# A change to a kernel

A Trainium2 kernel in Tile. Each change is traced through the code before it is run; then its result is given, and at the end why.

## The inputs

From the reference program:

~~~python
D_MODEL = 1024
BATCH = 1
SEQ = 128
DEPTH = 2
DEC_BATCH = 1
DEC_SEQ = 512
PAST_LEN = 128
GRID_W = 64
EPS = 1e-6
CHUNK = 64
SHORT_CONV = 3
N_EVEN = (DEPTH + 1) // 2
N_ODD = DEPTH // 2
HY_W = D_MODEL // 2
HY_ORDER = 2
HY_EMB = 33
HY_BANDS = (HY_EMB - 1) // 2
HY_FILTER_HIDDEN = 64
HY_TARGET = 1e-2
HY_FAST = 0.3
HY_SLOW = 1.5
M_HEADS = 4
M_DH = (D_MODEL // 2) // M_HEADS
M_W = M_HEADS * M_DH
EV_CONV = 3 * HY_W + 2 * M_W
EV_PROJ = EV_CONV + 2 * M_W + 4 * M_HEADS
EV_OUT_IN = HY_W + M_W
SSD_INNER = 2 * D_MODEL
SSD_HEADDIM = 64
SSD_HEADS = SSD_INNER // SSD_HEADDIM
SSD_GROUPS = 8
SSD_HPG = SSD_HEADS // SSD_GROUPS
SSD_STATE = 128
SSD_CONV_DIM = SSD_INNER + 2 * SSD_GROUPS * SSD_STATE
OD_PROJ = SSD_INNER + SSD_CONV_DIM + 2 * SSD_HEADS
FFN_HIDDEN = -(-8 * D_MODEL // (3 * 256)) * 256
kernel_name = "hybrid_hyena_mlstm_ssd_prefix_diffusion_step"
~~~

The reference program's inputs, by name, type and shape:

~~~text
x_prompt: float32 [1, 128, 1024]
x_sample: float32 [1, 512, 1024]
state_mlstm_C: float32 [1, 1, 2, 4, 128, 128]
state_mlstm_n: float32 [1, 1, 2, 4, 128]
state_mlstm_m: float32 [1, 1, 2, 4]
state_ssd: float32 [1, 1, 2, 32, 64, 128]
c: float32 [1, 1024]
c_ctx: float32 [1024]
mod_w: float32 [2, 1024, 6144]
mod_b: float32 [2, 6144]
norm1_g: float32 [2, 1024]
norm2_g: float32 [2, 1024]
ffn_w1: float32 [2, 1024, 2816]
ffn_w3: float32 [2, 1024, 2816]
ffn_w2: float32 [2, 2816, 1024]
final_g: float32 [1024]
ev_in_w: float32 [1, 1024, 3600]
ev_conv_w: float32 [1, 3, 2560]
ev_conv_b: float32 [1, 2560]
hy_w1: float32 [1, 33, 64]
hy_b1: float32 [1, 64]
hy_w2: float32 [1, 64, 64]
hy_b2: float32 [1, 64]
hy_w3: float32 [1, 64, 2048]
hy_freq: float32 [1, 64]
hy_bias: float32 [1, 2, 512]
m_gate_b: float32 [1, 16]
m_norm_g: float32 [1, 512]
ev_out_w: float32 [1, 1024, 1024]
od_in_w: float32 [1, 1024, 6208]
od_conv_w: float32 [1, 3, 4096]
od_conv_b: float32 [1, 4096]
ssd_dt_bias: float32 [1, 2, 32]
ssd_A_log: float32 [1, 2, 32]
ssd_D: float32 [1, 32]
ssd_norm_g: float32 [1, 2048]
od_out_w: float32 [1, 2048, 1024]
~~~

## The kernel

This version passes the check below. Parts that the changes do not touch are left out, as marked.

~~~python
from contextlib import nullcontext
import numpy as np
import concourse.bass as bass
import concourse.tile as tile
from concourse import mybir
F32 = mybir.dt.float32
F32R = mybir.dt.float32r
BF16 = mybir.dt.bfloat16
AF = mybir.ActivationFunctionType
ALU = mybir.AluOpType
T = 640
NC = 128
TA = 384
SEGS = ((0, 128), (128, 384), (384, 640))
GRP = ((0, 384), (384, 640))
CLS = ((0, 128, 0), (128, 640, 1))
LAG = 3
HT = 1
# ... lines 19 to 34 stand in the diff
NF = 7
NR = 8
PS = dict(mm=4, aux=3, md=1)
PM = dict(mm=3, aux=5)
HB = 10
# ... lines 40 to 42 left out
PD = "md"
PI = "md"
# ... lines 45 to 57 left out
def units(tiles):
# ... lines 59 to 68 left out
def layout(P):
    P = {k: np.asarray(v) for k, v in P.items()}
    A = {}
# ... lines 72 to 81 left out
    modb = np.repeat(P["mod_b"].reshape(2, 6, 8, 128).transpose(3, 0, 1, 2)[..., None], 2, -1)
    g = np.stack([P["norm1_g"][0], P["norm2_g"][0], P["norm1_g"][1], P["norm2_g"][1], P["final_g"]])
    ng = np.repeat(g.reshape(5, 8, 128).transpose(2, 0, 1)[..., None], 2, -1)
# ... lines 85 to 140 left out
    A["evw"] = units(np.concatenate([weight_tiles(wg), wt[16:20], wt[12:16], wo, wt[EV_ORDER]], 0))
# ... lines 142 to 236 left out
    A.update(selq=selq, selv=selv, onq=onq, onv=onv, dmask=dm, ind=ind, gm=gm)
class Kern:
    def __init__(self, tc, I, O):
        self.tc, self.nc, self.I, self.O = tc, tc.nc, I, O
    def build(self):
        tc = self.tc
        with tc.tile_pool(name="const", bufs=1) as cp, \
             tc.tile_pool(name="w", bufs=1) as wp, \
             tc.tile_pool(name="hbuf", bufs=1) as hp, \
             tc.tile_pool(name="tmp", bufs=1) as tp, \
             tc.tile_pool(name="dram", bufs=1, space=bass.MemoryType.DRAM) as dp:
# ... lines 248 to 250 left out
            rp = tc.tile_pool(name="root", bufs=1, side="right", reuse_waits="tile")
# ... lines 252 to 254 left out
            with self.psum("o", mm=3, aux=3, md=2):
                last = self.odd()
# ... lines 257 to 263 left out
    class PsumPhase:
        def __init__(self, k, name):
            self.k, self.pool = k, k.tc.tile_pool(name="ps" + name, bufs=1, space=bass.MemoryType.PSUM,
# ... lines 267 to 271 left out
    def tick(self, n=1):
        for _ in range(n):
            while self.bg:
                try:
                    next(self.bg[0])
# ... lines 277 to 282 left out
    def even(self):
        nc, tc, I = self.nc, self.tc, self.I
        right = dict(bufs=1, side="right", reuse_waits="tile")
        cvp = tc.tile_pool(name="cv", bufs=1, reuse_waits="tile")
        self.cv = cvp.__enter__()
        with tc.tile_pool(name="mat", **right) as matp:
            with tc.tile_pool(name="qkv", **right) as vp:
# ... lines 290 to 314 stand in the diff
                    self.tick(99)
                    self.settle()
                with self.psum("m", **PM), tc.tile_pool(name="ml", **right) as mp:
                    self.mlstm(mp)
                    self.z = [None] * 4
                    self.hyena_in(get, range(HB), "mm")
                    self.tick(99)
            with self.psum("h", fw=4, iv=3, md=1), tc.tile_pool(name="hy", **right) as yp:
# ... lines 323 to 328 left out
                self.get = self.stream(I["evow"], NE)
                n, m, Y = 0, HB, {}
                for i, step in enumerate(HS.split()):
                    if i == MD:
                        self.bg.append(self.mod(1, HM, yp, 2))
                    if step[0] == "h":
                        self.hyena_in(get, range(m, m + int(step[1])), "iv")
                        m += int(step[1])
                    elif step[0] == "x":
# ... lines 338 to 346 left out
                    else:
                        o, half = int(step[1]), int(step[2])
# ... lines 349 to 386 left out
    def load_mats(self, p, after=None):
        nc, I = self.nc, self.I
        if after is not None:
# ... lines 390 to 397 left out
    def load_inv(self, p, m, after=None):
        nc, I = self.nc, self.I
        if after is not None:
            nc.gpsimd.tensor_copy(m[:, :, 0, 0:1], after.unsqueeze(1).to_broadcast([128, 8, 1]))
# ... lines 402 to 405 left out
        self.invc = p.tile([128, 2, 2, 132], F32R, name="invc")
        nc.gpsimd.dma_start(self.invc, I["invc"])
        self.fix = p.tile([128, 258], F32R, name="fix")
        nc.gpsimd.dma_start(self.fix, I["fix"])
# ... lines 410 to 419 stand in the diff
        c2 = float(np.float32(2 * np.pi - c1))
# ... lines 421 to 427 stand in the diff
        nc.gpsimd.tensor_copy(c[:, 0:1], after)
        nc.sync.dma_start(c, self.I["hyc"])
        self.fl = dict(delta=c[:, 0:512], negt=c[:, 512:524], sgn=c[:, 524:525])
        w = p.tile([128, 2048], F32R, name="hyw3")
        for i in range(4):
            cs = slice(512 * i, 512 * i + 512)
            r = self.t(p, (128, 512), ("kw0", "kw1", "ksum", "win")[i])
            nc.gpsimd.tensor_copy(r[:, 0:1], after)
            nc.sync.dma_start(r, self.I["hyw3"][:, cs])
            nc.scalar.activation(w[:, cs], r, AF.Copy)
            nc.vector.tensor_tensor(w[64:128, cs], r[64:128], w[64:128, cs].bitcast(F32), op=ALU.subtract)
        self.fl["hyw3"] = w
    def sines(self, p, a, b):
        nc = self.nc
        w2, hv = b[:, 0:64], b[:, 64:67]
        fb = p.tile([64, 2], F32, name="hyfb")
        nc.vector.tensor_scalar(fb, hv[:, 1:3], hv[:, 0:1], None, op0=ALU.mult)
        h2, h2l = (p.tile([128, 1536], F32R, name=n) for n in ("h2", "h2l"))
# ... lines 446 to 460 stand in the diff
            cs = slice(512 * i, 512 * i + 512)
# ... lines 462 to 469 stand in the diff
        self.kd = self.dp.tile([2, 4, 128, 2, 512], F32, name="kd")
        self.kdc = self.dp.tile([2, 2, 128, 512], F32, name="kdc")
        tt, pool, add, sub = nc.vector.tensor_tensor, nc.gpsimd.tensor_tensor, ALU.add, ALU.subtract
        fl = lambda v: v.rearrange("p a b -> p (a b)")
        for o, half in [(o, h) for o in range(2) for h in range(2)]:
            acc = self.t(p, (128, 2, 256), "kacc", 1)
            parts_ = []
            for ut in range(2):
                s, d = self.windowed(p, h2, o, half, [F * 256 + ut * 128 for F in range(4)],
                                     [F * 2 + ut for F in range(4)], acc, ut == 0)
                f = self.t(p, (128, 4, 256), "kb", 6)
# ... lines 481 to 484 left out
                H = self.t(p, (128, 4, 256), "kb", 6, F32R)
                L = self.t(p, (128, 4, 256), "kb", 6, F32R)
                self.split(fl(f), fl(H), fl(L))
                parts_.append((H, L))
                yield
            self.hy_norm(acc, 0, o, half, 128)
            for q in range(4):
                ps = self.ps("aux")
                for f in range(2):
                    for ut in range(2):
                        H, L = parts_[ut]
                        mh, ml = (self.fwd[q, s][:, ut, 128 * f:128 * f + 128] for s in range(2))
                        o_ = ps[:, 256 * f:256 * f + 256]
# ... lines 498 to 511 left out
            H = self.t(p, (128, 2, 256), "kb", 6, F32R)
            L = self.t(p, (128, 2, 256), "kb", 6, F32R)
            self.split(fl(f), fl(H), fl(L))
            ps = self.ps("aux")
            for q in range(2):
                o_ = ps[:, 256 * q:256 * q + 256]
# ... lines 518 to 525 left out
    def windowed(self, p, h2, o, half, c0, tcol, acc, first):
# ... lines 527 to 529 left out
        for j in range(2):
            win = self.t(p, (128, 2, 256), "win", 1)
            ps = self.ps("aux")
            for i in range(2):
                F = 2 * j + i
                nc.scalar.activation(win[:, i], f_["delta"][:, 256 * half:256 * half + 256], AF.Exp,
                                     scale=f_["negt"][:, tcol[F]:tcol[F] + 1])
                w = j * 1024 + o * 512 + 256 * half
                o_, cs, ws = ps[:, 256 * i:256 * i + 256], slice(c0[F], c0[F] + 128), slice(w, w + 256)
# ... lines 539 to 554 left out
        ps = self.ps("aux")
# ... lines 556 to 561 left out
    def shifts(self, pool, p, scale=1.0, bias=0.0):
# ... lines 563 to 565 left out
    def conv(self, p, y, w, raw=None):
        nc = self.nc
        U = self.U[self.nconv % len(self.U)]
        self.nconv += 1
        src = ((1, 0, p[0][:, 0:128]), (130, 128, p[0][:, 128:384]), (386, 384, p[1][:, 0:256]))
# ... lines 571 to 583 left out
    def hy_forward(self, p, half, o):
        nc = self.nc
        fl = lambda v: v.rearrange("p a b -> p (a b)")
        pa, pd, pc = self.ps("fw"), self.ps("fw"), self.ps("fw")
# ... lines 588 to 605 left out
        src = {"a": (aH, aL), "d": (dH, dL)}
        Y = {}
        for par in range(2):
            C, S = self.ps("fw"), self.ps("fw")
            for ps, q, (H, L) in ((C, 2 * par, src["ad"[par]]), (S, 2 * par + 1, src["da"[par]])):
                for f in range(2):
                    o_ = ps[:, 256 * f:256 * f + 256]
# ... lines 613 to 621 left out
            if half:
                slots = [self.hb(x, 2 * par + i, 512) for i in range(2) for x in "HL"]
            else:
                slots = [self.t(p, (128, 512), f"Y{par}{i}", 1, F32R) for i in range(4)]
            Y["re", par], Y["im", par] = slots[0:2], slots[2:4]
            self.spectral(p, C, S, kC, kS, 512, 256 if par == 0 else 0, slots)
        C = self.ps("fw")
        for q in range(2):
            o_ = C[:, 256 * q:256 * q + 256]
# ... lines 631 to 636 left out
        slots = [self.t(p, (128, 256), f"Yc{i}", 2, F32R) for i in range(4)]
# ... lines 638 to 640 left out
    def hy_inverse(self, p, half, o, Y):
        nc = self.nc
        for ci in range(2):
            ct = 2 * half + ci
            cs = slice(128 * ci, 128 * ci + 128)
            z, gate = self.z[ct], self.t(p, (128, 641), "gate", 1)
            nc.sync.dma_start(gate, self.cvd[4 * (o + 1) + ct])
            pv, pvc = (self.hnorm[:, s, o, ct:ct + 1] for s in range(2))
            U, V = self.ps("iv"), self.ps("iv")
# ... lines 650 to 661 left out
            for q, nm in enumerate(("re", "im")):
                H, L = Y[nm, 2]
                nc.tensor.matmul(Uc[:, 0:132], H[:, cs], self.invc[:, 0, q], start=q == 0, stop=False)
                nc.tensor.matmul(Uc[:, 0:132], L[:, cs], self.invc[:, 0, q], start=False, stop=False)
                nc.tensor.matmul(Uc[:, 0:132], H[:, cs], self.invc[:, 1, q], start=False, stop=q == 1)
            us = self.t(p, (128, 390), "us", 1)
            nc.scalar.activation(us[:, 0:258], U[:, 0:258], AF.Copy, scale=pv)
            nc.scalar.activation(us[:, 258:390], Uc[:, 0:132], AF.Copy, scale=pvc)
            y = self.t(p, (128, 641), "hyy", 1)
            stt, add, sub = nc.vector.scalar_tensor_tensor, ALU.add, ALU.subtract
# ... lines 672 to 678 left out
            nc.gpsimd.tensor_tensor(z, z, gate, op=ALU.mult)
    def spectral(self, p, C, S, kC, kS, n, fix, out):
# ... lines 681 to 684 left out
        nc.vector.tensor_tensor(t2, S, kS, op=ALU.mult)
        nc.vector.tensor_tensor(t3, C, kS, op=ALU.mult)
        nc.vector.tensor_tensor(t4, S, kC, op=ALU.mult)
        nc.gpsimd.tensor_tensor(t3, t3, t4, op=ALU.add)
        if fix:
            nc.vector.tensor_tensor(t3[0:1, 0:fix], t1[0:1, 0:fix], t2[0:1, 0:fix], op=ALU.add)
# ... lines 691 to 704 stand in the diff
        self.mlstm_gates(p, G1)
        for b in range(8):
            if b == 4:
                self.values(p)
                self.q4 = self.t(p, (128, 4, T), "q4")
            y = self.t(self.cv, (128, 641), "stage", 2)
            self.conv(self.block(get, (1 + b) * 8, self.hH, self.hL) if b else pk, y, self.evcw[:, (16 + b if b < 4 else 8 + b)])
            if b == WB:
                self.mlstm_weights(p)
            o = (self.k4 if b < 4 else self.q4)[:, b % 4]
            for s, e, q in ((0, 128, 0), (128, 640, 1)):
                nc.scalar.activation(o[:, s:e], y[:, s + q:e + q], AF.Tanh)
                nc.vector.scalar_tensor_tensor(o[:, s:e], o[:, s:e], 1.0, y[:, s + q:e + q],
                                               op0=ALU.add, op1=ALU.mult)
            next(self.filt, None)
        for h in range(4):
            pr = self.block(get, (9 + h) * 8, self.hH, self.hL)
            y = self.t(self.cv, (128, 641), "stage", 2)
            for g, (s, e) in enumerate(GRP):
                nc.scalar.activation(y[:, s:e], pr[g], AF.Tanh, scale=0.5)
            nc.vector.tensor_scalar(y[:, 0:T], y[:, 0:T], 1.0, self.mng[:, h:h + 1], op0=ALU.add, op1=ALU.mult)
            nc.scalar.dma_start(self.od[h], y[:, 0:640])
            next(self.filt, None)
    def values(self, p):
        nc, I = self.nc, self.I
        self.v4 = [p.tile([128, 4, 129], F32, name=f"v4{c}") for c in range(5)]
        for half in range(2):
            w = [self.unit_split(I["wv"][half, ku]) for ku in range(2)]
            for t in range(5):
# ... lines 734 to 736 left out
                for k in range(8):
                    h, l = (v[:, (k % 4) * 256:(k % 4) * 256 + 256] for v in w[k // 4])
                    nc.tensor.matmul(ps, self.hH[k][:, ts], h, start=k == 0, stop=False)
                    nc.tensor.matmul(ps, self.hL[k][:, ts], h, start=False, stop=False)
                    nc.tensor.matmul(ps, self.hH[k][:, ts], l, start=False, stop=k == 7)
                nc.scalar.activation(self.v4[t][:, 2 * half:2 * half + 2, 0:128],
                                     ps.rearrange("p (h e) -> p h e", h=2), AF.Copy)
                if t % 2 == 0:
                    next(self.filt, None)
# ... lines 746 to 757 left out
            nc.vector.scalar_tensor_tensor(q, q, c[k], x, op0=ALU.add, op1=ALU.mult)
        nc.vector.scalar_tensor_tensor(q, q, c[0], s, op0=ALU.add, op1=ALU.mult)
        return q
    def mlstm_gates(self, p, G1):
        nc, I = self.nc, self.I
        stt = nc.vector.scalar_tensor_tensor
        w = self.t(p, (128, 4, T), "q4")
        c = p.tile([128, 7], F32, name="mlc")
        nc.sync.dma_start(c, I["mlc"])
        m0c, d0, sel = c[:, 0:1], c[:, 1:5], c[:, 5:7]
        mrst, LF, B, u = (w[0:64, i] for i in range(4))
        nc.sync.dma_start(mrst, I["mrst"][0:64])
        e, *l1 = (w[64:128, i] for i in range(4))
        nc.scalar.activation(e, G1[64:128], AF.Abs)
        nc.scalar.activation(e, e, AF.Exp, scale=-1.0)
        l1 = self.log1p(l1, e)
        stt(LF, G1[64:128], 0.0, l1, op0=ALU.min, op1=ALU.subtract)
        MM = self.t(p, (128, T), "rb")
# ... lines 776 to 781 left out
        for d, r in ((0, slice(0, 4)), (1, slice(32, 36))):
# ... lines 783 to 787 left out
        nc.vector.tensor_tensor(u, G1[0:64], B, op=ALU.subtract)
        nc.vector.tensor_tensor(MN[64:128], B, M, op=ALU.subtract)
# ... lines 790 to 814 left out
    def mlstm_weights(self, p):
        nc, I = self.nc, self.I
# ... lines 817 to 833 left out
        nc.scalar.activation(em, pm[:, 0:320].rearrange("p (c d x) -> p c d x", d=2, x=32)[:, :, :, 0:4], AF.Exp,
                             scale=-1.0)
        self.ml = M, MN, MP, UL, sel, wa, em
    def mlstm(self, p):
        nc, I = self.nc, self.I
        stt = nc.vector.scalar_tensor_tensor
        k4, q4, v4 = self.k4, self.q4, self.v4
# ... lines 841 to 845 left out
        fr = self.t(p, (128, T), "xm")
# ... lines 847 to 868 left out
            ps = self.ps("aux")
# ... lines 870 to 874 left out
        C = {}
# ... lines 876 to 887 left out
                ps = self.ps("aux")
# ... lines 889 to 910 left out
            ps = self.ps("aux")
# ... lines 912 to 914 left out
        later, self.hs = [], []
        for c in range(5):
# ... lines 917 to 921 left out
                g = self.ps("aux")
                nc.tensor.matmul(g, UR[d][:, cs], t.rearrange("p h t -> p (h t)"), start=True, stop=src is XR)
                return g
            S = self.ps("aux")
# ... lines 926 to 928 left out
            for d in range(2):
# ... lines 930 to 932 left out
                W = self.t(p, (128, 512), "r", NR)
# ... lines 934 to 937 left out
                if c:
                    g = exponents(XR, d)
                    W = self.t(p, (128, 512), "r", NR)
# ... lines 941 to 949 left out
                    ps = self.ps("aux")
# ... lines 951 to 971 left out
    def odd(self):
        nc, tc, I = self.nc, self.tc, self.I
        right = dict(bufs=1, side="right", reuse_waits="tile")
# ... lines 975 to 978 left out
        with tc.tile_pool(name="yz", **right) as zp:
# ... lines 980 to 983 left out
            with tc.tile_pool(name="gate", **right) as self.gp:
                with tc.tile_pool(name="ssd", **right) as sp:
# ... lines 986 to 992 left out
    def od_out(self, acc, ng, gates):
        nc, tc, I = self.nc, self.tc, self.I
        right = dict(bufs=1, side="right", reuse_waits="tile")
        g1 = self.modA[1, 2]
        with tc.tile_pool(name="yk", **right) as kp, tc.tile_pool(name="nrmo", **right) as self.nq:
# ... lines 998 to 1031 left out
    def open_x(self, src):
        self.xp = self.tc.tile_pool(name="xres", bufs=1, reuse_waits="tile")
# ... lines 1034 to 1037 left out
    def load_x(self, src, after=None):
# ... lines 1039 to 1042 left out
    def ssd(self, p, acc):
        nc, I = self.nc, self.I
        stt = nc.vector.scalar_tensor_tensor
        get = self.stream(I["odw"], NPL)
# ... lines 1047 to 1065 left out
        for g in range(8):
            if g % 4 == 0:
                LT, RV, R = self.ssd_rows(p, k, QT, VT, g // 4)
# ... lines 1069 to 1110 left out
        v, ab, e, rst = q[0:4]
# ... lines 1112 to 1114 left out
        sh = self.shifts(p, pr, 1.0, k["dtv"][:, 0:1])
# ... lines 1116 to 1118 left out
        nc.scalar.activation(e, ab, AF.Exp, scale=-1.0)
# ... lines 1120 to 1143 left out
        ps = self.ps("aux")
# ... lines 1145 to 1152 left out
        ps = self.ps("aux")
# ... lines 1154 to 1164 left out
    def ssd_rows(self, p, k, QT, VT, s):
        nc = self.nc
        LT = []
        RV = self.t(p, (128, T), "RV", 1, F32R)
# ... lines 1169 to 1177 left out
                ps = self.ps("aux")
# ... lines 1179 to 1189 left out
    def ssd_group(self, p, k, g, cv, LT, RV, R, idb, mkb):
        nc, I = self.nc, self.I
# ... lines 1192 to 1206 left out
        S = {}
        s0 = self.t(p, (128, 2, 256), "S0", 1)
        nc.scalar.dma_start(s0, I["sS0"][g])
        S[0, 1], S[1, 4] = s0[:, 0], s0[:, 1]
# ... lines 1211 to 1214 left out
            ps = self.ps("aux")
# ... lines 1216 to 1224 left out
        E, W, EA = {}, {}, {}
# ... lines 1226 to 1238 left out
            ps = self.ps("aux")[:, 0:256]
# ... lines 1240 to 1252 left out
            ps = self.ps("aux")
# ... lines 1254 to 1275 left out
            pi = self.ps("aux")
# ... lines 1277 to 1296 left out
    def ps(self, tag="mm"):
        if tag == "ab":
            self.flip = not self.flip
            tag = ("mm", "aux")[self.flip]
        return self.pp.tile([128, 512], F32, name=tag, tag=tag, bufs=self.psb[tag])
    def hb(self, x, k, n=T):
        return self.t(self.hp, (128, 644), f"h{x}{k}", 1, F32R)[:, 0:n]
    def t(self, pool, shape, tag, bufs=1, dt=F32):
        return pool.tile(list(shape), dt, name=tag, tag=tag, bufs=bufs)
    def consts(self, p):
        nc, cp, I = self.nc, self.cp, self.I
        cond = self.t(self.tp, (128, 256), "modev")
        nc.sync.dma_start(cond.rearrange("p (k c) -> p k c", k=8), I["cond"])
        self.ones = cp.tile([128, 128], F32, name="ones")
        nc.vector.memset(self.ones, 1.0)
# ... lines 1312 to 1314 left out
        b = cp.tile([64, 67], F32, name="hyb")
        nc.sync.dma_start(b, I["hyb"])
        self.x = [self.t(self.hp, (128, 644), f"hL{d}")[:, 0:T] for d in range(8)]
        for d in range(8):
            nc.sync.dma_start(self.x[d], I["x"][:, d, :])
        cst = cp.tile([128, 493], F32, name="cst")
        nc.sync.dma_start(cst, I["cst"])
        self.ident = cst[:, 0:128]
        self.ng, self.modb, self.gateb, self.mng, self.evcw, self.hyb = (
# ... lines 1324 to 1327 left out
        self.scond = self.t(self.tp, (128, 256), "scond")
        nc.scalar.activation(self.scond, cond, AF.Silu)
        return a, b, [q4[:, 3 * T:4 * T], self.t(p, (128, T), "gates")]
    def raw_unit(self, src, n=1024):
# ... lines 1332 to 1385 stand in the diff
        def load(i):
            r = self.t(pool, (128, 1024), "modr", G)
            if after is not None and i < G - 1:
                nc.gpsimd.tensor_copy(r[:, 0:1], after)
            nc.sync.dma_start(r, self.I["modw"][6 * l + which[i // 8] - 2, i % 8])
            rs.append(r)
        for i in range(G):
            load(i)
        for i in range(n):
            self.open = i % 8 >= G
            yield
# ... lines 1397 to 1399 left out
            ps = ps if k0 else self.ps("md")
            for k in reversed(range(k0, k1)):
                r = rs.pop()
                for j in range(4):
                    with self.tc.high_priority() if k < k1 - 1 or j else nullcontext():
                        nc.tensor.matmul(ps[32 * j:32 * j + 32, 0:256], self.scond[:, 32 * k:32 * k + 32],
                                         r[:, 256 * j:256 * j + 256], start=k == G - 1, stop=k == 8 - G)
            for j in range(i + 1, min(i + 1 + G, n)):
                load(j)
# ... lines 1409 to 1411 left out
            ev = self.t(self.tp, (128, 256), "modev", 1)
            nc.scalar.activation(ev, ps[:, 0:256], AF.Copy)
            pt = self.ps("md")
# ... lines 1415 to 1417 left out
            src = pt[:, 0:256].rearrange("p (h j c) -> p j h c", h=2, j=4)
# ... lines 1419 to 1437 left out
        self.rb = self.rstd_from(accs, 1.0 / 1024, bits, wide)
        yield
    def rstd_from(self, accs, scale, bits=False, wide=False):
        *_, rb = self.rstd_steps(accs, scale, bits, wide)
        return rb
    def rstd_steps(self, accs, scale, bits, wide=False):
        nc = self.nc
        tag = "md" if self.psb["md"] > 1 else "mm"
        pc = self.ps(tag)
        for b in range(5):
            for i, a in enumerate(accs):
                nc.tensor.matmul(pc[:, b:b + 1], a[:, 128 * b:128 * b + 128], self.ones[:, 0:1],
                                 start=i == 0, stop=i == len(accs) - 1)
        r = self.t(self.nq, (128, 5), "rst", 2)
        ri = self.t(self.nq, (128, 5), "rsti", 2)
        v = self.t(self.nq, (128, 5), "rstv", 2)
        if bits:
            nc.vector.tensor_copy(v, pc[:, 0:5])
            self.rsqrt_bits(ri, v, scale, r)
        else:
            self.rsqrt(ri, pc[:, 0:5], scale, v, r)
        dg = accs[-1]
        rb = self.t(self.rp or self.nq, (128, T + 4 * wide), "rb", 1)
        parts_ = ((0, 320, 2), (320, T, 4)) if wide else ((0, T, 0),)
        if wide:
            for c in (0, 322):
                nc.gpsimd.memset(rb[:, c:c + 2], 1.0)
        yield
        for s, e in GRP:
            b0, b1 = s // 128, e // 128
            out = self.ps(tag)
            nc.vector.tensor_tensor(dg[:, s:e].rearrange("p (b t) -> p b t", t=128),
                                    self.ident.unsqueeze(1).to_broadcast([128, b1 - b0, 128]),
                                    ri[:, b0:b1].unsqueeze(2).to_broadcast([128, b1 - b0, 128]), op=ALU.mult)
            for b in range(b0, b1):
                nc.tensor.matmul(out[:, 128 * b - s:128 * b - s + 128], self.ones, dg[:, 128 * b:128 * b + 128],
                                 start=True, stop=True)
            for a, b, o in parts_:
                a, b = max(a, s), min(b, e)
                if a < b:
                    nc.scalar.activation(rb[:, a + o:b + o], out[:, a - s:b - s], AF.Copy)
        yield rb
    def rsqrt(self, out, ms, scale, v, t):
        nc = self.nc
        nc.vector.tensor_scalar(v, ms, scale, 1e-6, op0=ALU.mult, op1=ALU.add)
# ... lines 1483 to 1488 left out
    def rsqrt_bits(self, out, ms, scale, t):
        nc = self.nc
        I32 = mybir.dt.int32
        nc.vector.tensor_scalar(ms, ms, scale, 1e-6, op0=ALU.mult, op1=ALU.add)
        nc.vector.tensor_scalar(out.bitcast(I32), ms.bitcast(I32), -0.5, float(0x5F3759DF), op0=ALU.mult, op1=ALU.add)
        for _ in range(3):
# ... lines 1495 to 1533 stand in the diff
        self.split(r, h, lo, eng)
        return h, lo
    def stream(self, src, pool=0):
        nc = self.nc
        have = {}
        def get(i):
            u = i // 8
            if u not in have:
                if len(have) > 1:
                    del have[min(have)]
                have[u] = self.unit_split(src[u], nc.gpsimd if u < pool else None)
            h, lo = have[u]
            j = (i % 8) * 128
            return h[:, j:j + 128], lo[:, j:j + 128]
        return get
    def block(self, get, i0, rh, rl, tag="mm"):
        return self.blocks(get, [(i0, tag)], rh, rl)[0]
    def blocks(self, get, which, rh, rl, ks=None):
        nc = self.nc
        n, T_ = len(rh), rh[0].shape[-1]
        P = [(self.ps(tag)[:, 0:384], self.ps(tag)[:, 0:T_ - 384]) for _, tag in which]
        for k0, k1 in ks or ((0, n),):
            for (i0, _), (pA, pB) in zip(which, P):
                for k in range(k0, k1):
                    h, lo = get(i0 + k)
                    f, l = k == 0, k == n - 1
                    if k == 4 and self.mid:
                        self.tick()
                    nc.tensor.matmul(pA, h, rh[k][:, 0:384], start=f, stop=False)
                    nc.tensor.matmul(pB, h, rh[k][:, 384:T_], start=f, stop=False)
                    nc.tensor.matmul(pA, h, rl[k][:, 0:384], start=False, stop=False)
                    nc.tensor.matmul(pB, h, rl[k][:, 384:T_], start=False, stop=False)
                    nc.tensor.matmul(pA, lo, rh[k][:, 0:384], start=False, stop=l)
                    nc.tensor.matmul(pB, lo, rh[k][:, 384:T_], start=False, stop=l)
        self.tick()
        return P
    def ffn(self, l, last):
        nc = self.nc
        g2 = self.modA[l, 5]
        right = dict(bufs=1, side="right", reuse_waits="tile")
        with self.tc.tile_pool(name=f"hT{l}", **right) as hq, self.tc.tile_pool(name=f"fw{l}", **right) as wq:
            with self.tc.tile_pool(name=f"ffn{l}", **right) as fp:
# ... lines 1576 to 1578 left out
                if l == 0:
                    raw = self.raw_h(fp, self.modA[1, 1], self.modA[1, 0])
# ... lines 1581 to 1587 left out
    def raw_h(self, p, A, sh):
# ... lines 1589 to 1591 left out
        self.hH, self.hL = [], []
        for d in range(8):
            H, L = [self.hb(x, (d + 4) % 8, 642) for x in "HL"]
# ... lines 1595 to 1606 left out
    def norm_quads(self, hq, fp, A, sh, last):
        nc = self.nc
        X = {}
        N = 322
        vec, sub = nc.vector.tensor_tensor, ALU.subtract
        def parts_of(n, p, nms, tag):
            H, L = (self.t(p, (128, n), f"h{x}{tag}", 1, F32R) for x in "HL")
# ... lines 1614 to 1659 left out
    def run_units(self, l, p, wq, X, g):
        I = self.I
        U, T4, last, right = {}, [], [], {}
        hid = lambda j: HiddenTile(self, p, wq, I["w13"][l, j], X, j, j == 0)
        units = [hid(0)]
# ... lines 1665 to 1670 left out
        for step in PREP:
# ... lines 1672 to 1701 left out
        H, L = [self.hb(x, u.j - 18) for x in "HL"]
# ... lines 1703 to 1706 left out
    def hidden_parts(self, p, wq, units, i, U, T4, last):
# ... lines 1708 to 1710 left out
        N = 320
# ... lines 1712 to 1714 left out
        pool, sub, add = self.nc.gpsimd.tensor_tensor, ALU.subtract, ALU.add
# ... lines 1716 to 1728 left out
        hb = lambda i: [self.hb(x, i) for x in "HL"]
# ... lines 1730 to 1763 left out
    def finish(self, p, wq, uH, uL, g2):
# ... lines 1765 to 1767 left out
        W = []
# ... lines 1769 to 1811 left out
        pc = self.ps("ab")
# ... lines 1813 to 1817 left out
        r, ri, v = (w[:, 8 * i:8 * i + n] for i in range(3))
        self.rsqrt(ri, pc[:, 0:n], 1.0 / 1024, v, r)
        dg = accs[-1]
# ... lines 1821 to 1827 left out
        rb = self.t(self.nq, (128, 644), "nt0", 2)[:, 0:e - s]
# ... lines 1829 to 1840 left out
    def load(self):
        self.r = [self.k.raw_unit(self.src[i], 2 * self.n) for i in range(2)]
    def pair(self, where):
        pool, tag, bufs = where
        h, lo = (self.k.t(pool, (128, 1024), "wg" if tag == "g" else "w" + x + tag, bufs, F32R) for x in ("hi", "lo"))
# ... lines 1846 to 1870 left out
        h, lo = (self.k.t(self.p, (128, 512), "w" + x + "e", 1, F32R)[:, 0:self.n] for x in ("hi", "lo"))
# ... lines 1872 to 1874 left out
        self.A, self.C, self.D = [self.k.ps("ab")[:, 0:self.N] for _ in range(3)]
    def product(self, i, bank=None, first=None, ks=None):
        if i == 0 and bank is None:
            self.banks()
        if bank is None:
            bank, first = {1: self.D, 5: self.C, 2: self.C}.get(i, self.A), i in (0, 5, 1)
        a, b = OPERANDS[i]
        for k in ks or range(self.K):
            h, lo = (v[:, 128 * k:128 * k + 128] for v in self.W[a])
            xh, xl = self.X[b, k]
            for j, (w, x) in enumerate(((h, xh), (h, xl), (lo, xh))):
                self.k.nc.tensor.matmul(bank, w, x, start=first and k == j == 0, stop=k == self.K - 1 and j == 2,
                                        skip_group_check=not first)
# ... lines 1888 to 1890 left out
        self.k, self.p, self.src, self.X, self.e, self.g, self.W = k, p, src, U, e, g, {}
# ... lines 1892 to 1922 left out
        self.k, self.p, self.src, self.X, self.j, self.first, self.W = k, p, src, X, j, first, {}
# ... lines 1924 to 1932 left out
        vec, pool, add, mul = nc.vector.tensor_tensor, nc.gpsimd.tensor_tensor, ALU.add, ALU.mult
# ... lines 1934 to 1936 left out
        A, C, D = self.A, self.C, self.D
        E, F = [self.k.ps("ab")[:, 0:self.N] for _ in range(2)]
        for ks in ((0,), (1,), (2,), (3,)):
# ... lines 1940 to 1949 left out
        vec(self.u3, self.u3, A, op=add)
# ... lines 1951 to 1959 left out
        vec, pool, add, mul = nc.vector.tensor_tensor, nc.gpsimd.tensor_tensor, ALU.add, ALU.mult
# ... lines 1961 to 1985 left out
        stt, add, mul = nc.vector.scalar_tensor_tensor, ALU.add, ALU.mult
# ... lines 1987 to 1999 left out
    A = layout(inputs)
    nc = bacc.Bacc("TRN2", target_bir_lowering=False, num_devices=1, dynamic_dma_scratch_size=4096)
    I = {k: nc.dram_tensor("in_" + k, v.shape, mybir.dt.from_np(v.dtype), kind="ExternalInput").ap()
         for k, v in A.items()}
# ... lines 2004 to 2014 left out
~~~

## The check

Each version is built for the chip and then run in the instruction-level simulator with its race detector on. The run must end, and the outputs must be finite and agree with the reference within bounds. A version can fail by a data race, a semaphore race, a deadlock, NaN or inf, wrong values, a read of memory that it has not written, or a refusal by the build. The simulator fills memory that was never written with NaN and refuses most reads of bytes that still belong to an earlier tile. Tile gives a tile its slot at its first write; tiles of one tag take their slots in the order in which the code first writes them, while other ready work may be reordered; a deadlock over slots is found when the kernel is built.

## Change 1, to the kernel above

~~~diff
--- before.py
+++ after.py
@@ -19,16 +19,11 @@
 HS = "f00 f01 h2 x e2 i00 i01 f10 f11 e3 i10 e3 i11"
 HM = (0, 1, 2)
 WT = ("wraw", "whi", "wlo", "wraw", "whi", "wlo", "wraw")
-RA = (0, 1, 2, 3)
 LM = 7
-START = 'sssmmrmmmrmmmmmrgsssmmmmmmmmmmr'
-G0 = 4
 AV = (True, True)
 KT = 2
 WB = 5
 TP = (2, 4, 6)
-XP = (4, 5, 6, 7)
-LP = (1, 3, 5, 7)
 NPL = 12
 XG = (range(7), (1, 3))
 DS = (0, 1)
@@ -290,25 +285,16 @@
                 with self.psum("s", **PS), tc.tile_pool(name="filt", **right) as fp:
                     a, b, sq = self.consts(vp)
                     self.nq = vp
-                    m = self.mod_0([(self.wp, t, 4 if t == "wraw" else 2) for t in WT] +
-                                   [(fp, "kb", 6)] * 6 + [(fp, "modr", 4)] * 3)
-                    gens = dict(m=m, s=self.sines(fp, a, b), r=self.norm_0(sq))
-                    next(m)
                     get = self.stream(I["evw"])
-                    with tc.manual_schedule(engines={mybir.EngineType.PE}):
-                        for c in START:
-                            if c == "g":
-                                get(0), get(8)
-                            else:
-                                next(gens[c])
-                    h2 = self.h2
+                    with tc.manual_schedule():
+                        pr, pk, h2 = self.start(vp, fp, get, a, b, sq)
                     self.filter_loads(fp, self.mu[:, 0:1])
                     self.load_mats(matp, self.hL[LM].bitcast(F32)[:, 0:1])
                     self.filt = self.filter(fp, h2)
                     self.bg.append(self.mod(0, (2, 3, 4, 5), fp, 4, self.mu[:, 0:1]))
                     self.conv_pads(self.cv, 1)
                     self.mid = True
-                    self.mlstm_in(vp, get)
+                    self.mlstm_in(vp, get, pr, pk)
                     self.mid = False
                     for _ in self.filt:
                         pass
@@ -410,10 +396,11 @@
     def split(self, src, h, lo, eng=None):
         self.nc.scalar.activation(h, src, AF.Copy)
         (eng or self.nc.vector).tensor_tensor(lo, src, h.bitcast(F32), op=ALU.subtract)
-    def sine(self, a, b, ps, fr, fb):
+    def sine_steps(self, a, b, ps, fr, fb):
         nc = self.nc
         magic = float(1.5 * 2 ** 23)
         nc.scalar.activation(a, ps, AF.Identity, scale=fr, bias=fb)
+        yield
         nc.vector.tensor_scalar(b, a, float(1 / (2 * np.pi)), magic, op0=ALU.mult, op1=ALU.add)
         nc.vector.tensor_scalar(b, b, magic, None, op0=ALU.subtract)
         c1 = 6.28125
@@ -421,7 +408,9 @@
         nc.vector.scalar_tensor_tensor(a, b, -c1, a, op0=ALU.mult, op1=ALU.add)
         nc.vector.scalar_tensor_tensor(a, b, -c2, a, op0=ALU.mult, op1=ALU.add)
         nc.vector.tensor_scalar(a, a, 3.1415925, -3.1415925, op0=ALU.min, op1=ALU.max)
+        yield
         nc.scalar.activation(a, a, AF.Sin)
+        yield
     def filter_loads(self, p, after):
         nc = self.nc
         c = p.tile([128, 525], F32, name="hyc")
@@ -446,15 +435,15 @@
         nc.gpsimd.memset(h2l[64:128].bitcast(F32), 0.0)
         uv = [[self.t(p, (64, 512), t, KT if t == "kst" else 1) for t in ts]
               for ts in (("win", "kw0"), ("ksum", "kw1"), ("kst", "kst"))]
-        for i, (u, v) in enumerate(uv):
+        def third(i, u, v):
             ps = self.ps("aux")
             nc.tensor.matmul(ps[0:64, :], a[:, 0:64], a[:, 64 + 512 * i:576 + 512 * i], start=True, stop=True)
-            self.sine(u, v, ps[0:64, :], hv[:, 0:1], fb[:, 0:1])
             yield
-        for i, (u, v) in enumerate(uv):
+            yield from self.sine_steps(u, v, ps[0:64, :], hv[:, 0:1], fb[:, 0:1])
             ps = self.ps("aux")
             nc.tensor.matmul(ps[0:64, :], w2, u, start=True, stop=True)
-            self.sine(u, v, ps[0:64, :], hv[:, 0:1], fb[:, 1:2])
+            yield
+            yield from self.sine_steps(u, v, ps[0:64, :], hv[:, 0:1], fb[:, 1:2])
             for c in (768, 1408, 1472):
                 if c // 512 == i:
                     nc.vector.memset(u[:, c % 512:c % 512 + 1], 0.0)
@@ -462,8 +451,8 @@
             for j in range(2):
                 nc.scalar.activation(h2[64 * j:64 * j + 64, cs], u, AF.Copy)
             nc.vector.tensor_tensor(h2l[0:64, cs], u, h2[0:64, cs].bitcast(F32), op=ALU.subtract)
-            self.h2 = h2, h2l
             yield
+        return (h2, h2l), [third(i, u, v) for i, (u, v) in enumerate(uv)]
     def filter(self, p, h2):
         nc, f_ = self.nc, self.fl
         self.hnorm = self.cp.tile([128, 2, 2, 4], F32, name="hnorm")
@@ -691,14 +680,13 @@
         nc.gpsimd.tensor_tensor(t1, t1, t2, op=ALU.subtract)
         self.split(t1, out[0], out[1])
         self.split(t3, out[2], out[3])
-    def mlstm_in(self, p, get):
+    def mlstm_in(self, p, get, pr, pk):
         nc, I = self.nc, self.I
         self.od = self.dp.tile([4, 128, T], F32, name="od")
         self.cvd = {}
         self.k4 = self.t(self.cv, (128, 4, T), "k4")
         for v in (self.evcw[:, 12:20], self.mng):
             nc.vector.tensor_scalar(v, v, 0.5, None, op0=ALU.mult)
-        pr, pk = self.blocks(get, ((0, "mm"), (8, "mm")), self.hH, self.hL, ((0, 4), (4, 8)))
         G1 = self.t(p, (128, T), "gates")
         for g, (s, e) in enumerate(GRP):
             nc.scalar.activation(G1[:, s:e], pr[g], AF.Identity, bias=self.gateb)
@@ -1332,54 +1320,6 @@
         r = self.t(self.wp, (128, 1024), "wraw", 4)[:, 0:n]
         self.nc.sync.dma_start(r, src)
         return r
-    def mod_0(self, slots):
-        nc = self.nc
-        ms = {v: self.cp.tile([128, 8, 2], F32, name=f"mod0_{v}") for v in (0, 1)}
-        self.modA[0, 0], self.modA[0, 1] = ms[0], ms[1]
-        rs = []
-        def load(n, gate=None):
-            for _ in range(n):
-                i = len(rs)
-                p, tag, bufs = slots[i]
-                r = self.t(p, (128, 1024), tag, bufs)
-                if gate is not None and i < 15:
-                    nc.gpsimd.tensor_copy(r[:, 0:1], gate)
-                nc.sync.dma_start(r, self.I["mod0"][i // 8, 1 - i // 4 % 2, i % 4])
-                rs.append(r)
-        load(8)
-        def turn(half, v, ps, ev):
-            hs = slice(4 * half, 4 * half + 4)
-            pt = self.ps()
-            nc.tensor.transpose(pt[:, 0:128], ev, self.ident)
-            nc.vector.tensor_tensor(ms[v][:, hs], pt[:, 0:128].rearrange("p (j c) -> p j c", j=4)[:, :, 0:2],
-                                    self.modb[:, 0, v, hs], op=ALU.add)
-            if v:
-                nc.vector.scalar_tensor_tensor(ms[v][:, hs], ms[v][:, hs], 1.0, self.ng[:, 0, hs],
-                                               op0=ALU.add, op1=ALU.mult)
-        yield
-        for half in range(2):
-            if half:
-                load(8, rs[G0][:, 0:1])
-            last = None
-            for v in (1, 0):
-                ps = self.ps()
-                for k in range(8):
-                    r = rs[8 * half + 4 * (1 - v) + k // 2]
-                    for j in range(4):
-                        o = 512 * (k % 2) + 128 * j
-                        nc.tensor.matmul(ps[32 * j:32 * j + 32, 0:128], self.scond[:, 32 * k:32 * k + 32],
-                                         r[:, o:o + 128], start=k == 0, stop=k == 7)
-                    if k % 2:
-                        yield
-                    if k == 1 and last:
-                        turn(half, *last)
-                        yield
-                ev = self.t(self.tp, (128, 256), "modev", 1)[:, 0:128]
-                nc.scalar.activation(ev, ps[:, 0:128], AF.Copy)
-                last = v, ps, ev
-            turn(half, *last)
-            self.mu = r
-            yield
     def mod(self, l, which, pool, G, after=None):
         nc = self.nc
         n, rs = 8 * len(which), []
@@ -1495,39 +1435,169 @@
             nc.vector.scalar_tensor_tensor(t, out, -0.5, out, op0=ALU.mult, op1=ALU.mult)
             nc.vector.tensor_tensor(t, t, ms, op=ALU.mult)
             nc.vector.scalar_tensor_tensor(out, t, 1.5, out, op0=ALU.add, op1=ALU.mult)
-    def norm_0(self, more):
+    def start(self, p, fp, get, a, b, more):
         nc = self.nc
         k4 = self.t(self.cv, (128, 4, T), "k4")
-        sq = [k4[:, i] for i in range(4)] + [self.t(self.cv, (128, 641), "stage", 2)[:, 0:T] for _ in range(2)]
-        sq += more
-        for d in range(8):
+        sq = [k4[:, i] for i in range(4)] + [self.t(self.cv, (128, 641), "stage", 2)[:, 0:T] for _ in range(2)] + more
+        ms = {v: self.cp.tile([128, 8, 2], F32, name=f"mod0_{v}") for v in (0, 1)}
+        self.modA[0, 0], self.modA[0, 1] = ms[0], ms[1]
+        slots = [(self.wp, t, 4 if t == "wraw" else 2) for t in WT] + [(fp, "kb", 6)] * 6 + [(fp, "modr", 4)] * 3
+        rs = []
+        def load(n):
+            for _ in range(n):
+                i = len(rs)
+                q, tag, bufs = slots[i]
+                r = self.t(q, (128, 1024), tag, bufs)
+                nc.sync.dma_start(r, self.I["mod0"][i // 8, 1 - i // 4 % 2, i % 4])
+                rs.append(r)
+        banks = {}
+        def mods(half, v, units):
+            for u in units:
+                if u == 0:
+                    banks[v] = self.ps("aux")
+                r = rs[8 * half + 4 * (1 - v) + u]
+                for k in (2 * u, 2 * u + 1):
+                    for j in range(4):
+                        o = 512 * (k % 2) + 128 * j
+                        nc.tensor.matmul(banks[v][32 * j:32 * j + 32, 0:128], self.scond[:, 32 * k:32 * k + 32],
+                                         r[:, o:o + 128], start=k == 0, stop=k == 7)
+        def evac(v):
+            ev = self.t(self.tp, (128, 256), "modev", 1)[:, 0:128]
+            nc.scalar.activation(ev, banks[v][:, 0:128], AF.Copy)
+            return ev
+        def turn(half, v, ev):
+            hs = slice(4 * half, 4 * half + 4)
+            pt = self.ps("aux")
+            nc.tensor.transpose(pt[:, 0:128], ev, self.ident)
+            nc.vector.tensor_tensor(ms[v][:, hs], pt[:, 0:128].rearrange("p (j c) -> p j c", j=4)[:, :, 0:2],
+                                    self.modb[:, 0, v, hs], op=ALU.add)
+            if v:
+                nc.vector.scalar_tensor_tensor(ms[v][:, hs], ms[v][:, hs], 1.0, self.ng[:, 0, hs],
+                                               op0=ALU.add, op1=ALU.mult)
+        h2, S = self.sines(fp, a, b)
+        load(8)
+        pc = self.ps("md")
+        def square(d):
             nc.scalar.activation(sq[d], self.x[d], AF.Square)
-        for i, (a, b) in enumerate(((0, 1), (2, 3), (4, 5), (0, 2), (6, 7), (4, 6), (0, 4))):
-            (nc.gpsimd if i in RA else nc.vector).tensor_tensor(sq[a], sq[a], sq[b], op=ALU.add)
-        rb = self.rstd_steps(sq[:1], 1.0 / 1024, True)
-        next(rb)
-        yield
-        rb = next(rb)
-        for d in range(8):
-            (nc.gpsimd if d in XP else nc.vector).tensor_tensor(self.x[d], self.x[d], rb, op=ALU.mult)
-        yield
+            for c in range(5):
+                nc.tensor.matmul(pc[:, c:c + 1], sq[d][:, 128 * c:128 * c + 128], self.ones[:, 0:1],
+                                 start=d == 0, stop=d == 7)
+        def step(i, n=1):
+            for _ in range(n):
+                next(S[i])
+        for i in range(3):
+            step(i)
+        step(0)
+        square(0)
+        step(0)
+        square(1)
+        step(1)
+        square(2)
+        step(1)
+        square(3)
+        step(2)
+        square(4)
+        step(2)
+        for d in (5, 6, 7):
+            square(d)
+        for i in range(3):
+            step(i)
+        load(0)
+        r, ri, v = [self.t(p, (128, 5), n, 1) for n in ("rst", "rsti", "rstv")]
+        nc.vector.tensor_copy(v, pc[:, 0:5])
+        self.rsqrt_bits(ri, v, 1.0 / 1024, r)
+        mods(0, 1, range(4))
+        ev = evac(1)
+        rb, dg = self.t(p, (128, T), "rb", 1), sq[7]
+        outs = []
+        for s, e in GRP:
+            b0, b1 = s // 128, e // 128
+            nc.vector.tensor_tensor(dg[:, s:e].rearrange("p (b t) -> p b t", t=128),
+                                    self.ident.unsqueeze(1).to_broadcast([128, b1 - b0, 128]),
+                                    ri[:, b0:b1].unsqueeze(2).to_broadcast([128, b1 - b0, 128]), op=ALU.mult)
+            out = self.ps()
+            for c in range(b0, b1):
+                nc.tensor.matmul(out[:, 128 * c - s:128 * c - s + 128], self.ones, dg[:, 128 * c:128 * c + 128],
+                                 start=True, stop=True)
+            nc.scalar.activation(rb[:, s:e], out[:, 0:e - s], AF.Copy)
+        turn(0, 1, ev)
+        for i in range(3):
+            step(i)
+        mods(0, 0, range(4))
+        get(0), get(8)
+        load(8)
+        def root(d):
+            nc.vector.tensor_tensor(self.x[d], self.x[d], rb, op=ALU.mult)
+        for d in range(2):
+            root(d)
+        step(0)
+        ev = evac(0)
+        turn(0, 0, ev)
+        step(1)
         A, sh = self.modA[0, 1], self.modA[0, 0]
-        self.hH, self.hL = [], []
-        for d in range(8):
-            hH, hL = self.hb("H", d), self.hb("L", d)
-            tt = self.t(self.cv, (128, 641), "stage", 2)[:, 0:T]
+        self.hH, self.hL, tts = [self.hb("H", d) for d in range(8)], [], {}
+        def scaled(d):
+            tts[d] = tt = self.t(self.cv, (128, 641), "stage", 2)[:, 0:T]
             for s, e, c in CLS:
-                a, b = A[:, d, c:c + 1], sh[:, d, c:c + 1]
+                a_, b_ = A[:, d, c:c + 1], sh[:, d, c:c + 1]
                 if d in TP:
-                    nc.scalar.activation(tt[:, s:e], self.x[d][:, s:e], AF.Identity, scale=a, bias=b)
+                    nc.scalar.activation(tt[:, s:e], self.x[d][:, s:e], AF.Identity, scale=a_, bias=b_)
                 else:
-                    nc.vector.tensor_scalar(tt[:, s:e], self.x[d][:, s:e], a, b, op0=ALU.mult, op1=ALU.add)
-            nc.scalar.activation(hH, tt, AF.Copy)
-            (nc.gpsimd if d in LP else nc.vector).tensor_tensor(hL, tt, hH.bitcast(F32), op=ALU.subtract)
-            self.hH.append(hH)
+                    nc.vector.tensor_scalar(tt[:, s:e], self.x[d][:, s:e], a_, b_, op0=ALU.mult, op1=ALU.add)
+            nc.scalar.activation(self.hH[d], tt, AF.Copy)
+        def low(d):
+            hL = self.hb("L", d)
+            nc.vector.tensor_tensor(hL, tts[d], self.hH[d].bitcast(F32), op=ALU.subtract)
             self.hL.append(hL)
-            if d % 4 == 3:
-                yield
+        scaled(0)
+        scaled(1)
+        root(2)
+        low(0)
+        root(3)
+        scaled(2)
+        low(1)
+        scaled(3)
+        step(2)
+        low(2)
+        low(3)
+        for d in range(4, 8):
+            root(d)
+        P = [(self.ps()[:, 0:TA], self.ps()[:, 0:T - TA]) for _ in range(2)]
+        def product(i, ks):
+            for k in ks:
+                h, lo = get(8 * i + k)
+                for w, x in ((h, self.hH), (h, self.hL), (lo, self.hH)):
+                    for o_, cs in zip(P[i], GRP):
+                        f, l = k == 0 and w is h and x is self.hH, k == 7 and w is lo
+                        nc.tensor.matmul(o_, w, x[k][:, cs[0]:cs[1]], start=f, stop=l)
+        product(0, range(4))
+        mods(1, 1, range(4))
+        ev = evac(1)
+        step(0)
+        turn(1, 1, ev)
+        product(1, range(4))
+        mods(1, 0, range(4))
+        ev = evac(0)
+        turn(1, 0, ev)
+        scaled(4)
+        scaled(5)
+        low(4)
+        scaled(6)
+        low(5)
+        scaled(7)
+        low(6)
+        low(7)
+        for i in range(2):
+            product(i, range(4, 8))
+        step(0)
+        step(1)
+        step(1)
+        step(2)
+        step(2)
+        for i in range(3):
+            step(i)
+        self.mu = rs[-1]
+        return P[0], P[1], h2
     def unit_split(self, src, eng=None):
         r = self.raw_unit(src.rearrange("p k c -> p (k c)"))
         h, lo = [self.t(self.wp, (128, 1024), f"w{x}", 2, F32R) for x in ("hi", "lo")]
~~~

### Trace

1. The hunks, in order.
 - Constants: `RA`, `START`, `G0`, `XP` and `LP` go.
 - `even`: `manual_schedule(engines={PE})` around the generator loop becomes `manual_schedule()` around `self.start(...)`. `mlstm_in` now receives `pr, pk`.
 - `sine` becomes `sine_steps`, with yields after Identity, after the vector work and after Sin.
 - `sines` returns three `third` generators. Each uses two `aux` banks in turn, and together they use SBUF tags `win`, `kw0`, `ksum`, `kw1`, `kst`.
 - `mlstm_in`: the `blocks` call goes.
 - `mod_0` and its gate copies go.
 - `norm_0` becomes `start`. It touches `aux` (3 banks), `mm` (4), `md` (1), tags `wraw` (4), `whi` and `wlo` (2 each), `kb` (6), `modr`, `modev` and `stage`, and the h tiles.

2. The `sines` generators. Each advance does: (1) first matmul into `aux`; (2) Identity on ScalarE, the only reader of that bank; (3) vector reduction; (4) Sin; (5) a new `self.ps("aux")` and the `w2` matmul; (6) Identity reading it; (7) vector; (8) Sin; (9) split into h2 and h2l. Calls for generator 0: one in the first loop, two around `square(0)`, one in the loop after the squares, one after `turn(0, 1, ev)`, one after the roots, then one after `mods(1, 1, ...)`, one before the final loop, one in it. That is nine, with no StopIteration. Generators 1 and 2 also count to nine. All of h2 is written before `return P[0], P[1], h2`.

3. `aux` banks, with `PS = dict(mm=4, aux=3, md=1)`. Tiles 1 to 3 are the first sine matmuls, all read by advance 2. Tile 4 is `banks[1]` in `mods(0, 1, range(4))`, read by `evac(1)`. Tile 5 is `pt` in `turn(0, 1, ev)`, read by its vector add. Then `for i in range(3): step(i)` is advance 5, giving tiles 6, 7 and 8. All three slots are now held, and their readers are the advance-6 Identities, which come later. The next line is `mods(0, 0, range(4))`, whose `banks[v] = self.ps("aux")` is tile 9. Its first write on TensorE must wait until tile 6, 7 or 8 is released. The earliest such release is the `step(0)` after the two `root` calls. Is that only a wait, or a cycle?

4. ScalarE between those points. After the `rb` copies, the program reaches `get(0), get(8)`. Each call runs `unit_split`, which allocates `whi` and `wlo` at 2 bufs in `self.wp`, and `split` does `nc.scalar.activation(h, src, AF.Copy)`. So two ScalarE writes, into the h tiles of units 0 and 1, precede the Identity of `step(0)`.

5. Owners of `whi`. The slot list is `WT = ("wraw","whi","wlo","wraw","whi","wlo","wraw")`, then six `kb`. `load(8)` gives rs[1] and rs[4] the two `whi` slots and rs[2] and rs[5] the two `wlo` slots, in the same pool under the same tags. In `mods(half, v, units)` the index is `8 * half + 4 * (1 - v) + u`: `mods(0, 1)` reads rs[0..3] and `mods(0, 0)` reads rs[4..7]. Hence `get(0)` takes the slot of rs[1], free after `mods(0, 1)`. `get(8)` needs a third holder gone. rs[4] is read only by `mods(0, 0)` at u=0, and unit 0's h is read by `product(0, ...)`, which TensorE issues after `mods(0, 0)`. Neither can be released while TensorE stands at `mods(0, 0)`.

6. The cycle. TensorE at `mods(0, 0)` waits for an `aux` slot, and that needs the Identity in `step(0)` on ScalarE. ScalarE stands before it at the copy of `get(8)`, waiting for the `whi` slot of rs[4], and that needs the TensorE matmuls of `mods(0, 0)`. Can another engine break it? Tiles 6 to 8 have no reader besides the Identities, and rs[4] none besides TensorE. Could ScalarE take the Identity first? The wrapper is now `tc.manual_schedule()` without the `engines={PE}` limit, so ScalarE follows the written order too, and its queue is strict FIFO by the Trainium skill's PSUM page. If the order were global, the block would come sooner, at tile 9 itself. The cycle stands in either reading.

7. `wraw`: rs[0], rs[3] and rs[6] hold three of four. `get(0)` takes the fourth, and `get(8)` the slot of rs[0], read by `mods(0, 1)`. That part closes. The cycle needs only `whi`.

8. The `md` bank. `square(d)` issues, for c in 0..4, a matmul to `pc[:, c:c + 1]` with `start=d == 0`. At d=0, c=0 sets column 0's bit; c=1 with start clears the bits of the whole bank; after c=4 only column 4 is marked. At d=1, columns 0 to 3 have start False on a clear bit, so they overwrite and the squares of d=0 are lost. The Trainium skill's PSUM page says a first matmul clears the whole 2 KiB bank over the written quadrants, and that open groups in one bank × quadrant lose partial sums this way. The removed code used `rstd_steps`, where each column finishes before the next starts. On a chip, tokens 0 to 511 would get a mean square from seven blocks out of eight: a finite but wrong rstd. This is a second fault, met only if the kernel runs.

9. `mods` writes rows 32j to 32j+31, a separate quadrant per j, so its starts do not clear each other. This closes with `banks[v][32 * j:32 * j + 32, 0:128]`.

10. `mm`: two `out` tiles, both read by the `rb` copies, then four for `P`. Four slots suffice. `modev` has one buffer: `cond` is read by Silu, and each `ev` is consumed by its `turn` before the next `evac`. In the second half rs[8..15] take five `kb` and three `modr`; with rs[7] that makes six `kb`, so there is no wait. `stage`: `scaled(2)` follows `low(0)`, and `scaled(3)` follows `low(1)`. In the second half `scaled(6)` follows `low(4)` and `scaled(7)` follows `low(5)`. These close.

11. Weighing. The cycle between `aux` and `whi` is present on every schedule that keeps ScalarE in written order, and it is found at build, ahead of any numeric result. The column-start fault in `pc` ranks second and would give wrong values on a chip. The remaining doubt is whether ScalarE may be reordered under `manual_schedule()`; in that case the `pc` fault would decide. The forecast is a deadlock over slots.

Verdict before the run: it deadlocks (chance of passing: 5 in 100).

### Result

The version deadlocked.

~~~text
DeadlockException: Deadlock detected!
Tile rb_700 (needed by I-701, InstMemset from kernel.py::765) is waiting for a slot of tag 'rb' (without tag= or offset=, a tile's tag is its name) of pool 'qkv' (bufs=1); all of that tag's slots are held by rb_273.
Tile whi_336 (needed by I-338, InstActivation from kernel.py::397) is waiting for a slot of tag 'whi' (without tag= or offset=, a tile's tag is its name) of pool 'w' (bufs=2); all of that tag's slots are held by whi_139, whi_330.
Tile aux_295 (needed by I-296, InstMatmult from kernel.py::1462) is waiting for a slot of tag 'aux' (without tag= or offset=, a tile's tag is its name) of pool 'pss' (bufs=3); all of that tag's slots are held by aux_289, aux_291, aux_293.
Tile wraw_1072 (needed by I-1073, InstDMACopy from kernel.py::1321) is waiting for a slot of tag 'wraw' (without tag= or offset=, a tile's tag is its name) of pool 'w' (bufs=4); all of that tag's slots are held by wraw_143, wraw_334, wraw_822, wraw_936.
Tile kw0_640 (needed by I-641, InstTensorCopy from kernel.py::424) is waiting for a slot of tag 'kw0' (without tag= or offset=, a tile's tag is its name) of pool 'filt' (bufs=1); all of that tag's slots are held by kw0_126.
Tile kw1_645 (needed by I-646, InstTensorCopy from kernel.py::424) is waiting for a slot of tag 'kw1' (without tag= or offset=, a tile's tag is its name) of pool 'filt' (bufs=1); all of that tag's slots are held by kw1_128.
Tile ksum_650 (needed by I-651, InstTensorCopy from kernel.py::424) is waiting for a slot of tag 'ksum' (without tag= or offset=, a tile's tag is its name) of pool 'filt' (bufs=1); all of that tag's slots are held by ksum_127.
Tile win_655 (needed by I-656, InstTensorCopy from kernel.py::424) is waiting for a slot of tag 'win' (without tag= or offset=, a tile's tag is its name) of pool 'filt' (bufs=1); all of that tag's slots are held by win_125.
[cut]
~~~

## Trying a fix

Step 6 found it: `aux_295` is the `mods(0, 0, ...)` bank behind `aux_289`, `aux_291`, `aux_293`; `whi_336` is `get(8)` behind `whi_139`, which is rs[4], and `whi_330`, unit 0. An Identity must precede the copies. Step 8's lost sums in `pc` need whole column groups.

~~~diff
--- before.py
+++ after.py
@@ -1480,7 +1480,4 @@
         def square(d):
             nc.scalar.activation(sq[d], self.x[d], AF.Square)
-            for c in range(5):
-                nc.tensor.matmul(pc[:, c:c + 1], sq[d][:, 128 * c:128 * c + 128], self.ones[:, 0:1],
-                                 start=d == 0, stop=d == 7)
         def step(i, n=1):
             for _ in range(n):
@@ -1501,4 +1498,8 @@
         for d in (5, 6, 7):
             square(d)
+        for c in range(5):
+            for d in range(8):
+                nc.tensor.matmul(pc[:, c:c + 1], sq[d][:, 128 * c:128 * c + 128], self.ones[:, 0:1],
+                                 start=d == 0, stop=d == 7)
         for i in range(3):
             step(i)
@@ -1524,4 +1525,5 @@
         for i in range(3):
             step(i)
+        step(0)
         mods(0, 0, range(4))
         get(0), get(8)
@@ -1531,5 +1533,4 @@
         for d in range(2):
             root(d)
-        step(0)
         ev = evac(0)
         turn(0, 0, ev)
~~~

The Identity now precedes both copies on ScalarE, so one `aux` slot frees, `mods(0, 0, ...)` runs and rs[4] is released. `turn(0, 0, ev)` reuses the slot that `evac(0)` frees. Each generator still advances nine times. Each `pc` column closes before the next starts; all eight squares stay live, and `stage` is reused only later. The remaining risk is another slot wait in the left-out lines or after `start`, where three fewer ticks run. Chance of passing: 80 in 100.

The patched version passed the check.

The run confirms that the build orders the patched version and that its values agree; it was not run on a chip. The moved `step(0)` cures the cycle. No run tested the `pc` hunk alone. "An Identity must precede the copies" and "need whole column groups" are too strong: an Identity ahead of the copy of `get(8)` alone, or one start and one stop for the bank, on its first and its last matmul, would also serve. Given up is most of the overlap of the `pc` matmuls with the squares: only those of column 0 for `d` from 0 to 6 can still start before `square(7)` is done.

## Why change 1 failed

The rule that decides it is that a slot is released only after its tile's last access, and under `tc.manual_schedule()` without an engine limit every engine keeps its written order. It comes from the code and the message. Before the change only PE was ordered manually, each sine matmul was followed at once by its `sine`, and `g` in `START` came after ten `m` steps, when half 0 had been read.

On a chip. The build stops while the instructions are being ordered, so no program exists and nothing reaches a chip.

The trace in hindsight. The forecast was right. Steps 3 to 6 decided it. The doubt in step 6, whether ScalarE keeps written order and whether the order is global, is settled: whi_330, whose first write is written after I-296, already holds a slot, so the order is not global, and ScalarE did not take the Identity ahead of I-338, or an `aux` slot would have come free. The second fault in step 8, `start=d == 0` on five interleaved columns of one bank, was never run without the deadlock. The patched version does not have it: each column of `pc` finishes its eight squares before the next column starts.

To carry over. When a change puts several engines under manual order, list for each tag with all slots held which later instruction frees one, and check that nothing before it in that engine's order waits, directly or through other engines, for something that can come only after the blocked instruction.
